# A change to a kernel

A Trainium2 kernel in raw Bass. Each change is traced through the code before it is run; then its result is given, and at the end why.

## The inputs

From the reference program:

~~~python
D_MODEL = 1024
BATCH = 1
SEQ = 256
DEPTH = 2
N_A_LAYERS = DEPTH // 2
N_B_LAYERS = DEPTH - N_A_LAYERS
D_RNN = D_MODEL
LRU_BLOCKS = 4
LRU_BLOCK_W = D_RNN // LRU_BLOCKS
CONV_W = 4
LRU_C = 8.0
N_HEADS = 8
HEAD_DIM = D_MODEL // N_HEADS
ROT_DIM = HEAD_DIM // 4
ROPE_THETA = 500000.0
MOBA_BLOCK = 256
MOBA_TOPK = 3
Q_CHUNK = 64
N_EXPERTS = 64
N_GROUPS = 8
TOPK_GROUPS = 4
TOPK_EXPERTS = 8
D_EXPERT = 256
D_SHARED = 256
ROUTED_SCALE = 2.5
MOE_ROW_BLOCK = 256
PLE_DIM = 256
DN_ALPHA = (2 * DEPTH) ** 0.25
DN_BETA = (8 * DEPTH) ** -0.25
LN_EPS = 1e-5
kernel_name = 'yoco_rglru_moba_moe_deepnorm'
~~~

The reference program's inputs, by name, type and shape:

~~~text
x: float32 [1, 256, 1024]
p: float32 [2, 1, 256, 256]
ln_g: float32 [2, 2, 1024]
ln_b: float32 [2, 2, 1024]
a_w_in: float32 [1, 1024, 2048]
a_b_in: float32 [1, 2048]
a_conv_w: float32 [1, 4, 1024]
a_conv_b: float32 [1, 1024]
a_gate_a_w: float32 [1, 4, 256, 256]
a_gate_a_b: float32 [1, 4, 256]
a_gate_i_w: float32 [1, 4, 256, 256]
a_gate_i_b: float32 [1, 4, 256]
a_lambda: float32 [1, 1024]
a_w_out: float32 [1, 1024, 1024]
kv_ln_g: float32 [1024]
kv_ln_b: float32 [1024]
w_kv: float32 [1024, 2048]
b_w_q: float32 [1, 1024, 1024]
b_w_o: float32 [1, 1024, 1024]
router_w: float32 [2, 1024, 64]
router_b: float32 [2, 64]
exp_w_gate: float32 [2, 64, 1024, 256]
exp_w_up: float32 [2, 64, 1024, 256]
exp_w_down: float32 [2, 64, 256, 1024]
sh_w_gate: float32 [2, 1024, 256]
sh_w_up: float32 [2, 1024, 256]
sh_w_down: float32 [2, 256, 1024]
ple_w: float32 [2, 256, 1024]
ple_gate_w: float32 [2, 1024, 1024]
~~~

## The kernel

This version passes the check below. Parts that the changes do not touch are left out, as marked.

~~~python
from contextlib import ExitStack
import numpy as np
import concourse.bass as bass
from concourse import mybir
F32 = mybir.dt.float32
F32R = mybir.dt.float32r
BF16 = mybir.dt.bfloat16
I32 = mybir.dt.int32
ALU = mybir.AluOpType
ACT = mybir.ActivationFunctionType
AX_X = mybir.AxisListType.X
P = 128
D = 1024
KC = D // P
T = 256
TC = T // P
HALF = 512
NH, DH = 8, 128
ROT = DH // 4
HR = ROT // 2
NE, NG, EPG = 64, 8, 8
TOPG, TOPE = 4, 8
DE = 256
FC = DE // P
ROUTED_SCALE = 2.5
PLE = 256
LAYERS = 2
ALPHA = float((2 * LAYERS) ** 0.25)
LN_EPS = 1e-5
KV_NORM = 2
LRU_C = 8.0
SCALE = float(DH) ** -0.5
CAP = 64
NJ = T // CAP
OVER = 32
NCOL = NJ * NE + 1
NOBLK = NJ * NE
TABLE = NE + OVER + 8
NITER_MIN = NE // 4
NITER_MAX = (NE + OVER) // 4
AWAY = 1000.0
UNIT = 2048
NUNITS = 18
EXPERT = 3 * UNIT
GU = KC * 2 * DE
C_ID, C_IOTA, C_ROPE = 0, P, P + CAP
C_QM = C_ROPE + TC * 2 * ROT
C_LT = C_QM + (NJ - 1) * NE
C_KK = C_LT + NG * NG
C_S1 = C_KK + 8
C_N = C_S1 + 1
V_BIN, V_CW, V_CB, V_GA, V_GI, V_LAM, V_KG, V_KB, V_N = 0, 16, 48, 56, 64, 72, 80, 88, 96
def build(nc, xt_d, x_d, pt_d, cst_d, cstb_d, chan_d, rows_d, tab_d, win_d, gates_d, wout_d, shared_d,
          router_d, experts_d, ple_d, pgate_d, wkv_d, wq_d, wo_d, out_d):
    ctx = ExitStack()
    with ctx:
        def sb(name, shape, dt=F32):
            return ctx.enter_context(nc.sbuf_tensor(name, shape, dt))
        def sem(name):
            return ctx.enter_context(nc.semaphore(name))
# ... lines 61 to 63 left out
        R = sb("scratch", [P, 3, KC, T])
        z_at, lnp_at, scratch_at = (base + i * TC * D * 4 for i in range(3))
        def split(name, shape, offset):
            return nc.alloc_sbuf_tensor_at(name, shape, F32R, offset=offset)
        W = sb("weights", [P, NUNITS, UNIT])
# ... lines 69 to 89 left out
        def cut(n):
            at[0] += n
            assert at[0] <= 3 * KC * T
            return flat[:, at[0] - n:at[0]]
        def cut_split(name, shape):
            n = int(np.prod(shape[1:]))
            at[0] += n
            return split(name, shape, scratch_at + (at[0] - n) * 4)
# ... lines 98 to 100 left out
        oh = cut_split("onehot", [P, TC, 2 * P])
        ohw = cut(TC * P).rearrange("p (c s) -> p c s", c=TC)
        sg = cut(DE)
        hh = cut(DE)
        hT = cut(DE).rearrange("p (f s) -> p f s", f=FC)
        ohT = cut_split("onehot_T", [P, T])
        y_hi = cut_split("y_hi", [P, D])
        y_lo = cut_split("y_lo", [P, D])
        wslot = sb("slot_weight", [P, 1])
        routw = flat[:, 4 * D:5 * D].rearrange("p (k e) -> p k e", k=KC)
        rt = flat[:, 5 * D:6 * D].rearrange("p (a c e) -> p a c e", a=8, c=TC)
        shT = R2[:, D:D + TC * DE].rearrange("p (f c s) -> p f c s", f=FC, c=TC)
        rankt = sb("rankt", [P, TC, NCOL])
        wgtt = sb("wgtt", [P, TC, NCOL])
        score, choice, cm, mrep, selm, w8 = (rt[:, i] for i in range(6))
        cmp2 = rt[:, 6:8]
# ... lines 117 to 132 left out
        PS = ctx.enter_context(nc.psum_tensor("ps", [P, 8, HALF], F32))
        ident = cst[:, C_ID:C_ID + P]
        iota = cst[:, C_IOTA:C_IOTA + CAP]
        small = sem("small_loaded")
        xt_in = sem("xT_loaded")
# ... lines 138 to 145 left out
        def S(name):
            if name not in names:
                names[name] = sem(name)
            return names[name]
        loaded_at, loads_of = {}, [0] * NUNITS
        def planned(name, u):
            loads_of[u] += 16
            loaded_at[name] = (u, loads_of[u])
            return u
        def E(s):
            return W[:, 3 * s:3 * s + 3, :].rearrange("p a n -> p (a n)")
# ... lines 157 to 183 left out
        def unit(name):
            return W[:, loaded_at[name][0], :]
        def kmajor(name):
            return unit(name).rearrange("p (k n) -> p k n", k=2)
        def arrived(eng, name):
            u, n = loaded_at[name]
            eng.wait_ge(unit_sem[u], n)
        def link(eng, s, counter, ins):
            counter[0] += 1
            ins.then_inc(s, 1)
            eng.wait_ge(s, counter[0])
        block = ctx.enter_context(nc.Block())
        @block.sync
        def _(sp):
            def load(name, src):
                sp.dma_start(unit(name), src).then_inc(unit_sem[loaded_at[name][0]], 16)
            def expert(L, s, e):
                sp.dma_start(E(s)[:, 0:GU], experts_d[L, e, :, 0:GU]).then_inc(S(f"gu{s // 2}_loaded_{L}"), 16)
                sp.dma_start(E(s)[:, GU:EXPERT], experts_d[L, e, :, GU:EXPERT]).then_inc(S(f"down{s // 2}_loaded_{L}"), 16)
# ... lines 203 to 219 left out
            expert(0, 1, 1)
            for i, u in enumerate(("sh2_0", "pg0_0", "pg1_0", "pg2_0")):
                sp.wait_ge(S("yb_mm"), 2 * i + 2)
                load(u, shared_d[0, 2] if i == 0 else pgate_d[0, i - 1])
# ... lines 224 to 226 left out
            def expert_loop(L):
                sp.wait_ge(S("table"), 1 * L + 1)
                n = sp.value_load(tab[0:1, L, 0, TABLE - 1:TABLE], min_val=NITER_MIN, max_val=NITER_MAX)
                with sp.Fori(1, n) as i:
                    for b in range(2):
                        es = [sp.value_load(tab[0:1, L, 1, bass.ds(i * 4 + 2 * b + s, 1)], min_val=0, max_val=NE - 1)
                              for s in range(2)]
                        sp.wait_ge(S(f"gu_mm_{L}"), i * 2 + (b - 1))
                        for s in range(2):
                            sp.dma_start(E(2 * b + s)[:, 0:GU],
                                         experts_d[L, bass.ds(es[s], 1), :, 0:GU].rearrange("a p n -> (a p) n")
                                         ).then_inc(S(f"gu{b}_loaded_{L}"), 16)
                        sp.wait_ge(S(f"down_mm_{L}"), i * 4 + (2 * b - 2))
                        for s in range(2):
                            sp.dma_start(E(2 * b + s)[:, GU:EXPERT],
                                         experts_d[L, bass.ds(es[s], 1), :, GU:EXPERT].rearrange("a p n -> (a p) n")
                                         ).then_inc(S(f"down{b}_loaded_{L}"), 16)
                last = sp.value_load(tab[0:1, L, 0, TABLE - 2:TABLE - 1], min_val=NITER_MIN - 1, max_val=NITER_MAX - 1)
                return n, last
            sp.wait_ge(S("shared_gu_mm"), TC)
            load("pg3_0", pgate_d[0, 3])
            load("ple_0", ple_d[0])
            sp.wait_ge(S("shared_down_mm"), 1)
            load("wk0", wkv_d[0, 0])
            n, last = expert_loop(0)
            sp.wait_ge(S("down_mm_0"), last * 4 + 2)
            for i in range(1, 4):
                load(f"wk{i}", wkv_d[0, i])
# ... lines 255 to 281 left out
            for c in range(TC):
                for h in range(2):
                    sp.wait_ge(S("x_out"), 4 + 2 * c + h + 1)
                    sp.dma_start(out_d[0, P * c:P * c + P, HALF * h:HALF * h + HALF],
                                 x_res[:, c, HALF * h:HALF * h + HALF]).then_inc(out_s, 16)
            sp.wait_ge(out_s, 16 * TC * 2)
        @block.tensor
        def _(pe):
            def mm(out, lhsT, rhs, first, last, shared_bank=False):
                return nc.tensor.matmul(out, lhsT, rhs, start=first, stop=last, skip_group_check=shared_bank)
            def bank(b, n=HALF):
                return PS[:, b, 0:n]
            pe.wait_ge(xt_in, 16)
            for b in range(KC):
# ... lines 296 to 300 left out
                for k in range(KC):
                    m = mm(bank(4 + b % 4, T), w[:, b % 2, k, :], xT[:, k, :], k == 0, k == KC - 1)
                m.then_inc(S("xb_mm"), 1)
            def gates(b):
# ... lines 305 to 311 left out
                for g in range(2):
                    w = unit(f"gates{g}").rearrange("p (n c d) -> p n c d", n=4, c=2)
                    for cc in range(2):
                        m = mm(PS[:, b % 4, g * T:g * T + T], w[:, n, cc, dc * P:dc * P + P],
                               xc[:, 2 * n + cc, :], cc == 0, cc == 1)
                m.then_inc(S("gate_mm"), 1)
            def y_block(b):
                if b % 2 == 0:
                    arrived(pe, f"win{4 + b // 2}")
                if b < 4:
                    pe.wait_ge(S("xb_out"), KC - 3 + b)
                else:
                    pe.wait_ge(S("gelu"), b - 3)
                w = unit(f"win{4 + b // 2}").rearrange("p (b k c) -> p b k c", b=2, k=KC)
                for k in range(KC):
                    m = mm(bank(4 + b % 4, T), w[:, b % 2, k, :], xT[:, k, :], k == 0, k == KC - 1)
                m.then_inc(S("yb_mm"), 1)
            for b in range(6):
# ... lines 330 to 334 left out
                y_block(b)
            pe.wait_ge(S("gate_out"), 2 * KC)
            for i in range(4):
                arrived(pe, f"wout{i}")
            pe.wait_ge(S("hy"), 1)
            for c in range(TC):
                for h in range(2):
                    for k in range(KC):
                        m = mm(bank(2 * c + h), yv[:, k, c * P:c * P + P],
                               kmajor(f"wout{k // 2}")[:, k % 2, h * HALF:h * HALF + HALF], k == 0, k == KC - 1)
                    m.then_inc(S("mix_mm"), 1)
            def transposes(src):
                for q in range(4):
                    for kk in range(2):
                        for c in range(TC):
                            k = 2 * q + kk
                            m = nc.tensor.transpose(PS[:, 4 + q, (2 * kk + c) * P:(2 * kk + c + 1) * P],
                                                    src[:, c, k * P:k * P + P], ident)
                    m.then_inc(S("xT_mm"), 1)
            def moe(L):
                pe.wait_ge(S("x1_out"), 4 * L + 2 * TC)
                transposes(x_res)
                for q in range(4):
                    pe.wait_ge(S("xT_out"), 4 * 3 * L + q + 1)
                pe.wait_ge(S("router_loaded"), 16 * (L + 1))
                for c in range(TC):
                    for k in range(KC):
                        m = mm(PS[:, 4, c * P:c * P + P], xT[:, k, c * P:c * P + P], routw[:, k, :], k == 0, k == KC - 1)
                m.then_inc(S("logit_mm"), 1)
                arrived(pe, f"sh0_{L}")
                arrived(pe, f"sh1_{L}")
                for c in range(TC):
                    for k in range(KC):
                        u = unit(f"sh{k // 4}_{L}").rearrange("p (k n) -> p k n", k=4)
                        m = mm(bank(5 + c), xT[:, k, c * P:c * P + P], u[:, k % 4, :], k == 0, k == KC - 1)
                    m.then_inc(S("shared_gu_mm"), 1)
                pe.wait_ge(S("picked"), 1 * L + 1)
                for c in range(TC):
                    for cc in range(c + 1):
                        mm(PS[:, 7, c * NE:c * NE + NE], upper_b if cc == c else ones_b, selb[:, cc, :],
                           cc == 0, cc == c)
                for cc in range(TC):
                    m = mm(PS[:, 7, TC * NE:TC * NE + NE], ones_b, selb[:, cc, :], cc == 0, cc == TC - 1)
                m.then_inc(S("rank_mm"), 1)
                pe.wait_ge(S("scored"), 1 * L + 1)
                for c in range(TC):
                    pe.wait_ge(S("shared_h"), 2 * L + c + 1)
                    for f in range(FC):
                        m = nc.tensor.transpose(PS[:, 4, (f * TC + c) * P:(f * TC + c + 1) * P],
                                                (sg, hh)[c][:, f * P:f * P + P], ident)
                    m.then_inc(S("shared_t_mm"), 1)
                pe.wait_ge(S("shared_t_out"), 1 * L + 1)
                arrived(pe, f"sh2_{L}")
                for c in range(TC):
                    for h in range(2):
                        for f in range(FC):
                            m = mm(bank(2 * c + h), shT[:, f, c, :],
                                   kmajor(f"sh2_{L}")[:, f, h * HALF:h * HALF + HALF], f == 0, False, True)
                m.then_inc(S("shared_down_mm"), 1)
                pe.wait_ge(S("over"), 1 * L + 1)
                mm(PS[0:1, 7, 256:256 + OVER], ovs[0:OVER, 0:1], ident[0:OVER, 0:OVER], True, True
                   ).then_inc(S("over_mm"), 1)
                def gather(q, bank_no):
                    for kk in range(2):
                        k = 2 * q + kk
                        for j, part in enumerate((x_hi, x_lo)):
                            for c in range(TC):
                                m = mm(PS[:, bank_no, kk * 2 * P:(kk + 1) * 2 * P], part[:, c, k * P:k * P + P],
                                       oh[:, c, :], j == 0 and c == 0, j == 1 and c == TC - 1)
                    m.then_inc(S(f"gather_mm_{L}"), 1)
                def scatter(last):
                    for c in range(TC):
                        for j, part in enumerate((y_hi, y_lo)):
                            for h in range(2):
                                m = mm(bank(2 * c + h), ohT[:, c * P:c * P + P], part[:, h * HALF:h * HALF + HALF],
                                       False, last and j == 1, True)
                    m.then_inc(S(f"scatter_mm_{L}"), 1)
                pe.wait_ge(S("x_split"), 2 * L + 2)
                pe.wait_ge(S(f"onehot_{L}"), 1)
                pe.wait_ge(S("table"), L + 1)
                for q in range(4):
                    gather(q, 4 + q)
                pe.sem_inc(S(f"turn_mm_{L}"), 1)
                n = pe.value_load(tab[0:1, L, 0, TABLE - 1:TABLE], min_val=NITER_MIN, max_val=NITER_MAX)
                with pe.Fori(0, n) as i:
                    for b in range(2):
                        g = i * 2 + b
                        pe.wait_ge(S(f"gu{b}_loaded_{L}"), i * 32 + 32)
                        if b == 0:
                            pe.wait_ge(S(f"gathered_{L}"), i * 4 + 4)
                        pe.wait_ge(S(f"hidden_{L}"), g + 1)
                        for k in range(KC):
                            for s in range(2):
                                m = mm(PS[s * CAP:s * CAP + CAP, 6, :], xg[:, k, b * P + s * CAP:b * P + s * CAP + CAP],
                                       E(2 * b + s)[:, k * 2 * DE:(k + 1) * 2 * DE], k == 0, k == KC - 1, True)
                        m.then_inc(S(f"gu_mm_{L}"), 1)
                        pe.wait_ge(S(f"y_out_{L}"), g * 2 + 2)
                        if b == 1:
                            pe.wait_ge(S(f"onehot_{L}"), i + 2)
                            gather(0, 4)
                            gather(1, 5)
                        pe.wait_ge(S(f"turned_{L}"), g + 1)
                        scatter(False)
                        if b == 1:
                            for q in (2, 3):
                                pe.wait_ge(S(f"gathered_{L}"), i * 4 + (3 + q))
                                gather(q, 2 + q)
                        pe.wait_ge(S(f"hidden_{L}"), g + 2)
                        for f in range(FC):
                            nc.tensor.transpose(PS[:, 7, f * P:f * P + P], hh[:, f * P:f * P + P], ident)
                        for c in range(TC):
                            m = nc.tensor.transpose(PS[:, 7, (2 + c) * P:(3 + c) * P], ohw[:, c, :], ident)
                        m.then_inc(S(f"turn_mm_{L}"), 1)
                        pe.wait_ge(S(f"down{b}_loaded_{L}"), i * 32 + 32)
                        pe.wait_ge(S(f"hidT_{L}"), g + 1)
                        if b == 1:
                            pe.wait_ge(S(f"gathered_{L}"), i * 4 + 8)
                        for h in range(2):
                            for f in range(FC):
                                for s in range(2):
                                    m = mm(PS[s * CAP:s * CAP + CAP, 4 + h, :], hT[:, f, s * CAP:s * CAP + CAP],
                                           E(2 * b + s)[:, GU + f * D + h * HALF:GU + f * D + h * HALF + HALF],
                                           f == 0, f == FC - 1, True)
                            m.then_inc(S(f"down_mm_{L}"), 1)
                pe.wait_ge(S(f"y_out_{L}"), n * 4 + 2)
                pe.wait_ge(S(f"turned_{L}"), n * 2 + 1)
                scatter(True)
            def ple(L):
                arrived(pe, f"ple_{L}")
                if L:
                    pe.wait_ge(S("ple_in_1"), 16)
                pe.wait_ge(S("moe_read"), 1 * L + 1)
                for t in range(TC * 2):
                    c, h = t // 2, t % 2
                    for k in range(2):
                        m = mm(bank(t), ptk[:, k, c * P:c * P + P],
                               kmajor(f"ple_{L}")[:, k, h * HALF:h * HALF + HALF], k == 0, k == 1)
                m.then_inc(S("ple_mm"), 1)
                pe.wait_ge(S("x2_out"), 4 * L + 2 * TC)
                transposes(x_res)
                for q in range(4):
                    pe.wait_ge(S("xT_out"), 4 * (3 * L + 1) + q + 1)
                    arrived(pe, f"pg{q}_{L}")
                for t in range(TC * 2):
                    c, h = t // 2, t % 2
                    for k in range(KC):
                        m = mm(bank(4 + t), xT[:, k, c * P:c * P + P],
                               kmajor(f"pg{k // 2}_{L}")[:, k % 2, h * HALF:h * HALF + HALF], k == 0, k == KC - 1)
                    m.then_inc(S("pgate_mm"), 1)
            moe(0)
            ple(0)
            pe.wait_ge(S("x_out"), TC * 2)
            transposes(x_res)
            pe.wait_ge(S("norm_z"), TC * (KV_NORM + 1))
            for q in range(4):
                for kk in range(2):
                    for c in range(TC):
                        k = 2 * q + kk
                        m = nc.tensor.transpose(PS[:, q, (2 * kk + c) * P:(2 * kk + c + 1) * P],
                                                z[:, c, k * P:k * P + P], ident)
                m.then_inc(S("hT_mm"), 1)
            for k in range(KC):
                pe.wait_ge(S("hT_out"), k + 1)
            def project(lhs, name, done, banks_free):
                for i in range(4):
                    arrived(pe, f"{name}{i}")
                for t in range(TC * 2):
                    c, h = t // 2, t % 2
                    if banks_free:
                        pe.wait_ge(S(banks_free), t + 1)
                    for k in range(KC):
                        m = mm(bank(4 + t), lhs[:, k, c * P:c * P + P],
                               kmajor(f"{name}{k // 2}")[:, k % 2, h * HALF:h * HALF + HALF], k == 0, k == KC - 1)
                    m.then_inc(S(done), 1)
            def head_transposes():
                for q in range(4):
                    for kk in range(2):
                        for c in range(TC):
                            m = nc.tensor.transpose(PS[:, q, (2 * kk + c) * P:(2 * kk + c + 1) * P],
                                                    tokm[:, c, (2 * q + kk) * P:(2 * q + kk + 1) * P], ident)
                    m.then_inc(S("heads_mm"), 1)
            for q in range(4):
                pe.wait_ge(S("xT_out"), 4 * 2 + q + 1)
            project(hkT, "wk", "k_mm", None)
            project(hkT, "wv", "v_mm", "k_rope")
            head_transposes()
            project(xT, "wq", "q_mm", "v_out")
            pe.wait_ge(S("q_rope"), 4)
            for q in range(4):
                pe.wait_ge(S("heads_out"), q + 1)
            head_transposes()
            for q in range(4):
                pe.wait_ge(S("heads_out"), 4 + q + 1)
            def head_scores(h):
                b = 4 + h % 2
                if h >= 2:
                    pe.wait_ge(S("exped"), h - 1)
                mm(PS[:, b, 0:P], qT[:, h, 0:P], kT[:, h, 0:P], True, False, True)
                mm(PS[:, b, 0:P], ident_b, causal_b, False, True, True)
                mm(PS[:, b, P:3 * P], qT[:, h, P:T], kT[:, h, :], True, False, True)
                mm(PS[:, b, 2 * P:3 * P], ident_b, causal_b, False, True, True).then_inc(S("score_mm"), 1)
            def head_turn(h):
                b = 6 + h % 2
                pe.wait_ge(S("probs"), h + 1)
                if h >= 2:
                    pe.wait_ge(S("probT_out"), h - 1)
                for j in range(3):
                    m = nc.tensor.transpose(PS[:, b, j * P:j * P + P], prob[:, h % 2, j * P:j * P + P], ident)
                m.then_inc(S("probT_mm"), 1)
            def head_values(h):
                b, o = (h // 2) % 2, (h % 2) * T
                pe.wait_ge(S("probT_out"), h + 1)
                if h >= 4 and h % 2 == 0:
                    pe.wait_ge(S("oT_out"), h // 2 - 1)
                mm(PS[:, b, o:o + T], vt[:, 0, h * P:h * P + P], prT[:, h % 2, 0:T], True, False, True)
                mm(PS[:, b, o + P:o + T], vt[:, 1, h * P:h * P + P], prT[:, h % 2, T:3 * P], False, True, True
                   ).then_inc(S("value_mm"), 1)
            for i in range(NH + 2):
# ... lines 553 to 561 left out
            for c in range(TC):
                for h in range(2):
                    for k in range(KC):
                        m = mm(bank(2 * c + h), oT[:, k, c * P:c * P + P],
                               kmajor(f"wo{k // 2}")[:, k % 2, h * HALF:h * HALF + HALF], k == 0, k == KC - 1)
                    m.then_inc(S("mix_mm"), 1)
            moe(1)
            ple(1)
        @block.scalar
        def _(act):
            def a(out, in_, f, **kw):
                return nc.scalar.activation(out, in_, f, **kw)
# ... lines 574 to 578 left out
            def load_norm(n):
                act.dma_start(lnp[:, :, :], rows_d[2 * n * D:2 * (n + 1) * D].rearrange("(a l e) -> a l e", a=1, l=2)
                              .broadcast_to([P, 2, D])).then_inc(S("norm_loaded"), 16)
# ... lines 582 to 611 left out
            def norm(q):
                for c in range(TC):
                    act.wait_ge(S("norm_var"), TC * q + c + 1)
                    a(lnv[:, c, 0:1], mv[:, c, 1:2], ACT.Sqrt, bias=eps[:, 0:1]).then_inc(S("norm_sd"), 1)
                    act.wait_ge(S("norm_rstd"), TC * q + c + 1)
                    a(z[:, c, :], (x_res if q == KV_NORM else z)[:, c, :], ACT.Identity, scale=lnv[:, c, 1:2],
                      bias=lnv[:, c, 2:3]).then_inc(S("norm_z"), 1)
            def even_banks(dst, name, n, first_bank=4):
                for q in (0, 2):
                    act.wait_ge(S(f"{name}_mm"), 4 * n + q + 1)
                    if q:
                        act.wait_ge(S(f"{name}_out"), 4 * n + q)
                    a(dst[:, 2 * q:2 * q + 2, :].rearrange("p k t -> p (k t)"), PS[:, first_bank + q, :], ACT.Copy
                      ).then_inc(S(f"{name}_out"), 1)
            def moe(L):
# ... lines 627 to 633 left out
                for c in range(TC):
                    act.wait_ge(S("shared_gu_mm"), 2 * L + c + 1)
                    a((sg, hh)[c], PS[:, 5 + c, 0:DE], ACT.Silu).then_inc(S("shared_silu"), 1)
                def gathered(q, bank_no):
                    a(xg[:, 2 * q:2 * q + 2, :].rearrange("p k s -> p (k s)"), PS[:, bank_no, :], ACT.Copy
                      ).then_inc(S(f"gathered_{L}"), 1)
# ... lines 640 to 644 left out
                with act.Fori(0, n) as i:
                    for b in range(2):
                        g = i * 2 + b
                        act.wait_ge(S(f"gu_mm_{L}"), g + 1)
                        act.wait_ge(S(f"hidden_{L}"), g + 1)
                        a(sg, PS[:, 6, 0:DE], ACT.Silu).then_inc(S(f"silu_{L}"), 1)
                        if b == 1:
                            for q in range(4):
# ... lines 653 to 655 left out
                        for h in range(2):
                            act.wait_ge(S(f"down_mm_{L}"), g * 2 + h + 1)
                            a(y_hi[:, h * HALF:h * HALF + HALF], PS[:, 4 + h, :], ACT.Copy, scale=wslot[:, 0:1]
                              ).then_inc(S(f"y_hi_{L}"), 1)
                load_norm(2 * L + 1)
            def ple(L):
                norm(3 * L + 1)
                even_banks(xT, "xT", 3 * L + 1)
                if L == 0:
                    load_norm(2)
                    act.wait_ge(S("ple_mm"), 1)
                    act.dma_start(ptk[:, :, :], pt_d[:, 1]).then_inc(S("ple_in_1"), 16)
                for t in range(TC * 2):
                    act.wait_ge(S("pgate_mm"), 4 * L + t + 1)
                    a(z[:, t // 2, (t % 2) * HALF:(t % 2) * HALF + HALF], PS[:, 4 + t, :], ACT.Sigmoid
                      ).then_inc(S("pgate"), 1)
            moe(0)
# ... lines 673 to 679 left out
            def copy_heads(done, mm_done):
                for t in range(TC * 2):
                    act.wait_ge(S(mm_done), t + 1)
                    a(tokm[:, t // 2, (t % 2) * HALF:(t % 2) * HALF + HALF], PS[:, 4 + t, :], ACT.Copy
                      ).then_inc(S(done), 1)
            act.wait_ge(S("hT_mm"), 4)
            copy_heads("k_copied", "k_mm")
            for t in range(TC * 2):
                act.wait_ge(S("v_mm"), t + 1)
                a(vt[:, t // 2, (t % 2) * HALF:(t % 2) * HALF + HALF], PS[:, 4 + t, :], ACT.Copy
                  ).then_inc(S("v_out"), 1)
            even_banks(kT, "heads", 0, 0)
# ... lines 692 to 694 left out
            def turned(h):
                act.wait_ge(S("probT_mm"), h + 1)
                if h >= 2:
                    act.wait_ge(S("value_mm"), h - 1)
                a(prT[:, h % 2, :], PS[:, 6 + h % 2, 0:3 * P], ACT.Copy).then_inc(S("probT_out"), 1)
            def heads_done(j):
                act.wait_ge(S("value_mm"), 2 * j + 2)
                a(oT[:, 2 * j:2 * j + 2, :].rearrange("p k t -> p (k t)"), PS[:, j % 2, :], ACT.Copy
                  ).then_inc(S("oT_out"), 1)
            for i in range(NH + 3):
# ... lines 705 to 712 left out
                if 1 <= i <= NH:
                    turned(i - 1)
                if i >= 3 and i % 2 == 1:
                    heads_done((i - 3) // 2)
            act.dma_start(routw, router_d).then_inc(S("router_loaded"), 16)
# ... lines 718 to 720 left out
        def _(pool):
            nc.gpsimd.memset(pads[:, :, 0:3], 0.0).then_inc(S("pads0"), 1)
            nc.gpsimd.memset(eps[:, :], LN_EPS).then_inc(S("pads0"), 1)
            nc.gpsimd.memset(onesr[:, :], 1.0).then_inc(S("pads0"), 1)
            nc.gpsimd.memset(rankt[:, :, NOBLK:NCOL], -AWAY).then_inc(S("pads0"), 1)
            nc.gpsimd.memset(wgtt[:, :, NOBLK:NCOL], 0.0).then_inc(S("pads0"), 1)
            pool.wait_ge(S("pads0"), 5)
            nc.gpsimd.memset(ovs[:, 2:4], 0.0).then_inc(zero_ok, 1)
            def moe(L):
                pool.wait_ge(S("x_split"), 2 * L + 1)
                nc.gpsimd.tensor_tensor(x_lo[:, :, :], x_res[:, :, :], x_hi[:, :, :].bitcast(F32), ALU.subtract
                                        ).then_inc(S("x_split"), 1)
                pool.wait_ge(S("table"), L + 1)
                for part in (y_hi, y_lo):
                    nc.gpsimd.memset(part[:, :].bitcast(F32), 0.0).then_inc(S(f"y_out_{L}"), 1)
                nc.gpsimd.memset(ohT[:, :].bitcast(F32), 0.0).then_inc(S(f"turned_{L}"), 1)
            moe(0)
            moe(1)
        @block.vector
        def _(dve):
            count = [0]
            def step(ins):
                link(dve, chain, count, ins)
# ... lines 744 to 791 left out
            def norm_stats(c, src):
                for h in range(2):
                    ins = v.bn_stats(stats[:, c, h, :], src[:, c, h * HALF:h * HALF + HALF])
                step(ins)
                v.bn_aggr(mv[:, c, :], stats[:, c, :, :].rearrange("p a b -> p (a b)")).then_inc(S("norm_var"), 1)
            def norm_scale(q, c):
                dve.wait_ge(S("norm_sd"), TC * q + c + 1)
                step(v.reciprocal(lnv[:, c, 1:2], lnv[:, c, 0:1]))
                v.scalar_tensor_tensor(lnv[:, c, 2:3], mv[:, c, 0:1], -1.0, lnv[:, c, 1:2], ALU.mult, ALU.mult
                                       ).then_inc(S("norm_rstd"), 1)
            def norm_gain(q, n, out):
                dve.wait_ge(S("norm_loaded"), 16 * (n + 1))
                for c in range(TC):
                    dve.wait_ge(S("norm_z"), TC * q + c + 1)
                    for h in range(2):
                        hs = slice(h * HALF, h * HALF + HALF)
                        v.tensor_tensor(x_res[:, c, hs], z[:, c, hs], lnp[:, 0, hs], ALU.mult).then_inc(chain, 1)
                        count[0] += 1
                    for h in range(2):
                        hs = slice(h * HALF, h * HALF + HALF)
                        dve.wait_ge(chain, count[0] - 1 + h)
                        v.tensor_tensor(x_res[:, c, hs], x_res[:, c, hs], lnp[:, 1, hs], ALU.add).then_inc(S(out), 1)
            def residual(c, h):
                hs = slice(h * HALF, h * HALF + HALF)
                return v.scalar_tensor_tensor(z[:, c, hs], x_res[:, c, hs], ALPHA, PS[:, 2 * c + h, :], ALU.mult, ALU.add)
            def norm1(L):
                for c in range(TC):
                    for h in range(2):
                        dve.wait_ge(S("mix_mm"), 4 * L + 2 * c + h + 1 if L else 4)
                        ins = residual(c, h)
                    step(ins)
                    norm_stats(c, z)
                for c in range(TC):
                    norm_scale(3 * L, c)
                norm_gain(3 * L, 2 * L, "x1_out")
            def odd_banks(dst, name, n, first_bank=4):
                for q in (1, 3):
                    dve.wait_ge(S(f"{name}_mm"), 4 * n + q + 1)
                    dve.wait_ge(S(f"{name}_out"), 4 * n + q)
                    v.tensor_copy(dst[:, 2 * q:2 * q + 2, :].rearrange("p k t -> p (k t)"), PS[:, first_bank + q, :]
                                  ).then_inc(S(f"{name}_out"), 1)
            def moe(L):
# ... lines 834 to 843 left out
                for c in range(TC):
                    mine = gs[:, c, :].unsqueeze(2).broadcast_to([P, NG, NG])
                    other = gs[:, c, :].unsqueeze(1).broadcast_to([P, NG, NG])
                    v.tensor_tensor(cmp2[:, 0, c, :].rearrange("p (a b) -> p a b", a=NG), other, mine, ALU.is_gt)
                    ins = v.tensor_tensor(cmp2[:, 1, c, :].rearrange("p (a b) -> p a b", a=NG), other, mine, ALU.is_equal)
                step(ins)
                step(v.tensor_tensor(cmp2[:, 1], cmp2[:, 1], cst[:, C_LT:C_LT + NE].unsqueeze(1).broadcast_to([P, TC, NE]),
# ... lines 851 to 861 left out
                for c in range(TC):
                    ins = v.max(top8[:, c, :], cm[:, c, :])
                step(ins)
                for c in range(TC):
                    ins = v.match_replace(mrep[:, c, :], top8[:, c, :], cm[:, c, :], -3e38)
                step(ins)
                step(v.tensor_tensor(selm, mrep, cm, ALU.not_equal))
                v.tensor_copy(selb[:, :, :], selm).then_inc(S("picked"), 1)
                step(v.tensor_tensor(w8, selm, score, ALU.mult))
                step(v.tensor_reduce(wsum[:, :, 0:1].rearrange("p c o -> p (c o)"), w8, AX_X, ALU.add))
                step(v.reciprocal(wsum[:, :, 1], wsum[:, :, 0]))
                for c in range(TC):
                    ins = v.tensor_scalar(w8[:, c, :], w8[:, c, :], wsum[:, c, 1:2], ROUTED_SCALE, ALU.mult, ALU.mult)
                step(ins)
                for c in range(TC):
                    ins = v.tensor_copy(wgtt[:, c, 0:NOBLK].rearrange("p (j e) -> p j e", j=NJ),
                                        w8[:, c, :].unsqueeze(1).broadcast_to([P, NJ, NE]))
                step(ins)
                for c in range(TC):
                    dve.wait_ge(S("shared_silu"), 2 * L + c + 1)
                    hid = (sg, hh)[c]
                    v.tensor_tensor(hid, hid, PS[:, 5 + c, DE:2 * DE], ALU.mult).then_inc(S("shared_h"), 1)
                dve.wait_ge(S("rank_mm"), 1 * L + 1)
                for j in range(1, NJ):
                    ins = v.tensor_scalar(ovr[:, 0, (j - 1) * NE:j * NE], PS[:, 7, TC * NE:TC * NE + NE],
                                          CAP * j + 0.5, None, ALU.is_gt)
                step(v.scalar_tensor_tensor(mrep, PS[:, 7, 0:TC * NE].rearrange("p (c e) -> p c e", c=TC), AWAY, selm,
                                            ALU.add, ALU.mult))
                for j in range(NJ):
                    v.tensor_scalar(rankt[:, :, j * NE:(j + 1) * NE], mrep, -AWAY - CAP * j, None, ALU.add)
                step(v.tensor_tensor_scan(ovr[:, 1, :], onesr[:, :], ovr[:, 0, :], 0.0, ALU.mult, ALU.add))
                step(v.scalar_tensor_tensor(ovr[:, 2, :], ovr[:, 1, :], cst[:, C_S1:C_S1 + 1], ovr[:, 0, :],
                                            ALU.is_equal, ALU.mult))
                step(v.scalar_tensor_tensor(ovr[:, 2, :], ovr[:, 2, :], 1.0, cst[:, C_QM:C_QM + (NJ - 1) * NE],
                                            ALU.mult, ALU.mult, accum_out=ovs[:, 0:1]))
                v.tensor_scalar(cm[:, 0, 0:8], cst[:, C_KK:C_KK + 8], ovr[:, 1, (NJ - 1) * NE - 1:(NJ - 1) * NE], None,
                                ALU.is_lt).then_inc(S("over"), 1)
                dve.wait_ge(S("over"), 1 * L + 1)
                step(v.tensor_reduce(ovs[:, 1:2], cm[:, 0, 0:8], AX_X, ALU.add))
                v.tensor_scalar(tab[0:1, L, 0, TABLE - 1:TABLE], ovs[0:1, 1:2], float(NITER_MIN), None, ALU.add)
                v.tensor_scalar(tab[0:1, L, 0, TABLE - 2:TABLE - 1], ovs[0:1, 1:2], float(NITER_MIN - 1), None, ALU.add)
                dve.wait_ge(S("shared_t_mm"), 2 * L + TC)
                v.tensor_copy(shT.rearrange("p f c s -> p (f c s)"), PS[:, 4, :]).then_inc(S("shared_t_out"), 1)
                dve.wait_ge(S("over_mm"), 1 * L + 1)
                step(v.tensor_scalar(tab[0:1, L, 0, NE:NE + OVER], PS[0:1, 7, 256:256 + OVER], float(NOBLK), None, ALU.add))
                v.tensor_scalar(tab[0:1, L, 1, NE:NE + OVER], tab[0:1, L, 0, NE:NE + OVER], NE - 1, None,
                                ALU.bitwise_and).then_inc(S("table"), 1)
                def onehot(cols):
                    for s in range(4):
                        for c in range(TC):
                            ins = v.tensor_scalar(oh[:, c, s * CAP:s * CAP + CAP], iota, rankt[:, c, bass.ds(cols[s], 1)],
                                                  None, ALU.is_equal)
                    ins.then_inc(S(f"onehot_{L}"), 1)
                onehot(range(4))
                dve.sem_inc(S(f"hidden_{L}"), 1)
                dve.wait_ge(S("table"), 1 * L + 1)
                n = dve.value_load(tab[0:1, L, 0, TABLE - 1:TABLE], min_val=NITER_MIN, max_val=NITER_MAX)
                def column(at):
                    return dve.value_load(tab[0:1, L, 0, bass.ds(at, 1)], min_val=0, max_val=NOBLK)
                with dve.Fori(0, n) as i:
                    for b in range(2):
                        g = i * 2 + b
                        if b == 0:
                            cols = [column(i * 4 + (4 + s)) for s in range(4)]
                            dve.wait_ge(S(f"gather_mm_{L}"), i * 4 + 4)
                            onehot(cols)
                        cols = [column(i * 4 + (2 * b + s)) for s in range(2)]
                        dve.wait_ge(S(f"turn_mm_{L}"), g + 1)
                        for s in range(2):
                            for c in range(TC):
                                v.tensor_scalar(ohw[:, c, s * CAP:s * CAP + CAP], iota, rankt[:, c, bass.ds(cols[s], 1)],
                                                wgtt[:, c, bass.ds(cols[s], 1)], ALU.is_equal, ALU.mult)
                        dve.wait_ge(S(f"silu_{L}"), g + 1)
                        v.tensor_tensor(hh, sg, PS[:, 6, DE:2 * DE], ALU.mult).then_inc(S(f"hidden_{L}"), 1)
                        dve.wait_ge(S(f"turn_mm_{L}"), g + 2)
                        v.tensor_copy(hT.rearrange("p f s -> p (f s)"), PS[:, 7, 0:DE]).then_inc(S(f"hidT_{L}"), 1)
                        v.tensor_reduce(wslot[:, 0:1], PS[:, 7, DE:DE + T], AX_X, ALU.max)
                        v.tensor_scalar(ohT[:, :], PS[:, 7, DE:DE + T], 0.0, None, ALU.is_gt
                                        ).then_inc(S(f"turned_{L}"), 1)
                        for h in range(2):
                            hs = slice(h * HALF, h * HALF + HALF)
                            dve.wait_ge(S(f"y_hi_{L}"), g * 2 + h + 1)
                            v.scalar_tensor_tensor(y_lo[:, hs], PS[:, 4 + h, :], wslot[:, 0:1], y_hi[:, hs].bitcast(F32),
                                                   ALU.mult, ALU.subtract).then_inc(S(f"y_out_{L}"), 1)
                return n
            def ple(L, n):
                norm2(L, n)
                odd_banks(xT, "xT", 3 * L + 1)
                for t in range(TC * 2):
                    c, hs = t // 2, slice((t % 2) * HALF, (t % 2) * HALF + HALF)
                    dve.wait_ge(S("pgate"), 4 * L + t + 1)
                    step(v.tensor_tensor(z[:, c, hs], z[:, c, hs], PS[:, t, :], ALU.mult))
                    v.tensor_tensor(x_res[:, c, hs], x_res[:, c, hs], z[:, c, hs], ALU.add).then_inc(S("x_out"), 1)
            def norm2(L, n):
                dve.wait_ge(S(f"scatter_mm_{L}"), n * 2 + 1)
                for c in range(TC):
                    for h in range(2):
                        ins = residual(c, h)
                ins.then_inc(S("moe_read"), 1)
                dve.wait_ge(S("moe_read"), L + 1)
                for c in range(TC):
                    norm_stats(c, z)
                for c in range(TC):
                    norm_scale(3 * L + 1, c)
                norm_gain(3 * L + 1, 2 * L + 1, "x2_out")
            dve.wait_ge(x_in, 16)
            n = moe(0)
            ple(0, n)
            dve.wait_ge(S("x_out"), TC * 2)
            for c in range(TC):
                norm_stats(c, x_res)
            for c in range(TC):
                norm_scale(KV_NORM, c)
            odd_banks(xT, "xT", 2)
            def rope(copied, done):
                for t in range(TC * 2):
                    c, hs = t // 2, slice((t % 2) * HALF, (t % 2) * HALF + HALF)
                    src = PS[:, 4 + t, :].rearrange("p (h d) -> p h d", d=DH)
                    dst = tokm[:, c, hs].rearrange("p (h d) -> p h d", d=DH)
                    tb = cst[:, C_ROPE + c * 2 * ROT:C_ROPE + (c + 1) * 2 * ROT]
                    cc = tb[:, 0:ROT].unsqueeze(1).broadcast_to([P, 4, ROT])
                    s_neg = tb[:, ROT:ROT + HR].unsqueeze(1).broadcast_to([P, 4, HR])
                    s_pos = tb[:, ROT + HR:2 * ROT].unsqueeze(1).broadcast_to([P, 4, HR])
                    if t:
                        dve.wait_ge(S(done), t)
                    dve.wait_ge(S(copied), t + 1)
                    v.tensor_tensor(ropet[:, 0], src[:, :, 0:ROT], cc, ALU.mult)
                    v.tensor_tensor(ropet[:, 1, :, 0:HR], src[:, :, HR:ROT], s_neg, ALU.mult)
                    step(v.tensor_tensor(ropet[:, 1, :, HR:ROT], src[:, :, 0:HR], s_pos, ALU.mult))
                    v.tensor_tensor(dst[:, :, 0:ROT], ropet[:, 0], ropet[:, 1], ALU.add).then_inc(S(done), 1)
            rope("k_copied", "k_rope")
            odd_banks(kT, "heads", 0, 0)
            rope("q_copied", "q_rope")
            odd_banks(qT, "heads", 1, 0)
            def probs(h):
                dve.wait_ge(S("exped"), h + 1)
                step(v.reciprocal(mxs[:, h, :, 3], mxs[:, h, :, 2]))
                v.tensor_scalar(prob[:, h % 2, 0:P], prob[:, h % 2, 0:P], mxs[:, h, 0, 3:4], None, ALU.mult)
                v.tensor_scalar(prob[:, h % 2, P:3 * P], prob[:, h % 2, P:3 * P], mxs[:, h, 1, 3:4], None, ALU.mult
                                ).then_inc(S("probs"), 1)
            for i in range(NH + 1):
                if i < NH:
                    dve.wait_ge(S("score_mm"), i + 1)
                    v.tensor_reduce(mxs[:, i, 0, 0:1], PS[:, 4 + i % 2, 0:P], AX_X, ALU.max)
                    step(v.tensor_reduce(mxs[:, i, 1, 0:1], PS[:, 4 + i % 2, P:3 * P], AX_X, ALU.max))
                    v.tensor_scalar(mxs[:, i, :, 1], mxs[:, i, :, 0], -SCALE, None, ALU.mult).then_inc(S("negmax"), 1)
                if i >= 1:
                    probs(i - 1)
            n = moe(1)
            ple(1, n)
def constants():
    c = np.zeros((P, C_N), np.float32)
    p = np.arange(P)
    c[:, C_ID:C_ID + P] = np.eye(P)
    c[:, C_IOTA:C_IOTA + CAP] = np.arange(CAP)
    inv = np.float32(500000.0) ** (-np.arange(0, ROT, 2, dtype=np.float32) / np.float32(ROT))
    ang = np.arange(T, dtype=np.float32)[:, None] * inv[None, :]
    cos, sin = np.cos(ang), np.sin(ang)
    rope = np.concatenate([cos, cos, -sin, sin], axis=1).reshape(TC, P, 2 * ROT).transpose(1, 0, 2)
    c[:, C_ROPE:C_ROPE + TC * 2 * ROT] = rope.reshape(P, -1)
    c[:, C_QM:C_QM + (NJ - 1) * NE] = np.arange(NE, NJ * NE) - NOBLK
    g = np.arange(NG)
    c[:, C_LT:C_LT + NG * NG] = (g[None, :] < g[:, None]).reshape(-1)
    c[:, C_KK:C_KK + 8] = 4 * np.arange(8)
    c[:, C_S1] = 1 + p
# ... lines 1027 to 1031 left out
def kernel(x, p, ln_g, ln_b, a_w_in, a_b_in, a_conv_w, a_conv_b, a_gate_a_w, a_gate_a_b, a_gate_i_w,
# ... lines 1033 to 1036 left out
    def chunks(w):
        w = np.asarray(w)
        return w.reshape(-1, P, w.shape[-1]).transpose(1, 0, 2)
    def units(w):
        return chunks(w).reshape(P, -1, UNIT).transpose(1, 0, 2)
    def channels(*vs):
        return np.concatenate([np.asarray(v).reshape(-1, P).T for v in vs], axis=1)
    def tokens(a):
        return chunks(a)
# ... lines 1046 to 1050 left out
    experts = np.empty((LAYERS, NE, P, EXPERT), np.float32)
    gu = experts[..., :GU].reshape(LAYERS, NE, P, KC, 2, DE)
    gu[..., 0, :] = wg.reshape(LAYERS, NE, KC, P, DE).transpose(0, 1, 3, 2, 4)
    gu[..., 1, :] = wu.reshape(LAYERS, NE, KC, P, DE).transpose(0, 1, 3, 2, 4)
    experts[..., GU:].reshape(LAYERS, NE, P, FC, D)[...] = wd.reshape(LAYERS, NE, FC, P, D).transpose(0, 1, 3, 2, 4)
    shared = np.stack([np.concatenate([
# ... lines 1057 to 1075 left out
    }
    nc = bacc.Bacc("TRN2", target_bir_lowering=False, num_devices=1, dynamic_dma_scratch_size=1024)
    arrays, args = {}, []
    for name, v in feeds.items():
        v = np.ascontiguousarray(v)
        arrays[f"in_{name}"] = v
        args.append(nc.dram_tensor(f"in_{name}", v.shape, mybir.dt.from_np(v.dtype), kind="ExternalInput").ap())
    args.append(nc.dram_tensor("out", (1, T, D), F32, kind="ExternalOutput").ap())
# ... lines 1084 to 1087 left out
~~~

## The check

Each version is built for the chip and then run in the instruction-level simulator with its race detector on. The run must end, and the outputs must be finite and agree with the reference within bounds. A version can fail by a data race, a semaphore race, a deadlock, NaN or inf, wrong values, a read of memory that it has not written, or a refusal by the build. The simulator fills memory that was never written with NaN and refuses most reads of bytes that still belong to an earlier tile.

## Change 1, to the kernel above

~~~diff
--- before.py
+++ after.py
@@ -402,12 +402,11 @@
                                 m = mm(PS[:, bank_no, kk * 2 * P:(kk + 1) * 2 * P], part[:, c, k * P:k * P + P],
                                        oh[:, c, :], j == 0 and c == 0, j == 1 and c == TC - 1)
                     m.then_inc(S(f"gather_mm_{L}"), 1)
-                def scatter(last):
-                    for c in range(TC):
-                        for j, part in enumerate((y_hi, y_lo)):
-                            for h in range(2):
-                                m = mm(bank(2 * c + h), ohT[:, c * P:c * P + P], part[:, h * HALF:h * HALF + HALF],
-                                       False, last and j == 1, True)
+                def scatter(c, last):
+                    for j, part in enumerate((y_hi, y_lo)):
+                        for h in range(2):
+                            m = mm(bank(2 * c + h), ohT[:, c * P:c * P + P], part[:, h * HALF:h * HALF + HALF],
+                                   False, last and j == 1, True)
                     m.then_inc(S(f"scatter_mm_{L}"), 1)
                 pe.wait_ge(S("x_split"), 2 * L + 2)
                 pe.wait_ge(S(f"onehot_{L}"), 1)
@@ -434,14 +433,17 @@
                             gather(0, 4)
                             gather(1, 5)
                         pe.wait_ge(S(f"turned_{L}"), g + 1)
-                        scatter(False)
+                        scatter(0, False)
                         if b == 1:
                             for q in (2, 3):
                                 pe.wait_ge(S(f"gathered_{L}"), i * 4 + (3 + q))
                                 gather(q, 2 + q)
                         pe.wait_ge(S(f"hidden_{L}"), g + 2)
                         for f in range(FC):
-                            nc.tensor.transpose(PS[:, 7, f * P:f * P + P], hh[:, f * P:f * P + P], ident)
+                            m = nc.tensor.transpose(PS[:, 7, f * P:f * P + P], hh[:, f * P:f * P + P], ident)
+                        m.then_inc(S(f"turn_h_{L}"), 1)
+                        scatter(1, False)
+                        pe.wait_ge(S(f"weighted_{L}"), g + 1)
                         for c in range(TC):
                             m = nc.tensor.transpose(PS[:, 7, (2 + c) * P:(3 + c) * P], ohw[:, c, :], ident)
                         m.then_inc(S(f"turn_mm_{L}"), 1)
@@ -458,7 +460,8 @@
                             m.then_inc(S(f"down_mm_{L}"), 1)
                 pe.wait_ge(S(f"y_out_{L}"), n * 4 + 2)
                 pe.wait_ge(S(f"turned_{L}"), n * 2 + 1)
-                scatter(True)
+                for c in range(TC):
+                    scatter(c, True)
             def ple(L):
                 arrived(pe, f"ple_{L}")
                 if L:
@@ -929,12 +932,15 @@
                         dve.wait_ge(S(f"turn_mm_{L}"), g + 1)
                         for s in range(2):
                             for c in range(TC):
-                                v.tensor_scalar(ohw[:, c, s * CAP:s * CAP + CAP], iota, rankt[:, c, bass.ds(cols[s], 1)],
-                                                wgtt[:, c, bass.ds(cols[s], 1)], ALU.is_equal, ALU.mult)
+                                ins = v.tensor_scalar(ohw[:, c, s * CAP:s * CAP + CAP], iota,
+                                                      rankt[:, c, bass.ds(cols[s], 1)],
+                                                      wgtt[:, c, bass.ds(cols[s], 1)], ALU.is_equal, ALU.mult)
+                        ins.then_inc(S(f"weighted_{L}"), 1)
                         dve.wait_ge(S(f"silu_{L}"), g + 1)
                         v.tensor_tensor(hh, sg, PS[:, 6, DE:2 * DE], ALU.mult).then_inc(S(f"hidden_{L}"), 1)
+                        dve.wait_ge(S(f"turn_h_{L}"), g + 1)
+                        v.tensor_copy(hT.rearrange("p f s -> p (f s)"), PS[:, 7, 0:DE]).then_inc(S(f"hidT_{L}"), 1)
                         dve.wait_ge(S(f"turn_mm_{L}"), g + 2)
-                        v.tensor_copy(hT.rearrange("p f s -> p (f s)"), PS[:, 7, 0:DE]).then_inc(S(f"hidT_{L}"), 1)
                         v.tensor_reduce(wslot[:, 0:1], PS[:, 7, DE:DE + T], AX_X, ALU.max)
                         v.tensor_scalar(ohT[:, :], PS[:, 7, DE:DE + T], 0.0, None, ALU.is_gt
                                         ).then_inc(S(f"turned_{L}"), 1)
@@ -953,7 +959,7 @@
                     step(v.tensor_tensor(z[:, c, hs], z[:, c, hs], PS[:, t, :], ALU.mult))
                     v.tensor_tensor(x_res[:, c, hs], x_res[:, c, hs], z[:, c, hs], ALU.add).then_inc(S("x_out"), 1)
             def norm2(L, n):
-                dve.wait_ge(S(f"scatter_mm_{L}"), n * 2 + 1)
+                dve.wait_ge(S(f"scatter_mm_{L}"), n * 4 + 2)
                 for c in range(TC):
                     for h in range(2):
                         ins = residual(c, h)
~~~

### Trace

1. The hunks in order.
- Hunk 1: `scatter(last)` becomes `scatter(c, last)`. A call writes banks `2*c` and `2*c+1`, reads `ohT[:, c*P:c*P+P]`, `y_hi`, `y_lo`, and increments `scatter_mm_{L}`.
- Hunk 2: PE calls `scatter(0, False)` at the old place. The `hh` transposes into `PS[:, 7, 0:256]` increment a new `turn_h_{L}`. Then come `scatter(1, False)`, a wait on a new `weighted_{L} >= g + 1`, and the `ohw` transposes into `PS[:, 7, 256:512]`, which increment `turn_mm_{L}`.
- Hunk 3: the final scatter is two calls.
- Hunk 4: the last `ohw` write on DVE increments `weighted_{L}`. The `hT` copy out of `PS[:, 7, 0:DE]` waits for `turn_h >= g + 1` and now stands before the `turn_mm >= g + 2` wait.
- Hunk 5: `norm2` waits for `scatter_mm >= n * 4 + 2`.

2. Does the `scatter_mm` count agree? Each half-trip `g` makes two increments, so each trip `i` makes four, and the tail adds two. With `n = 16` the total is 66, and `16 * 4 + 2 = 66`. All increments come from PE matmuls, and the Trainium skill, "TensorE: Matmul & The Clock Gate", states that matmuls start and end in program order. The value 66 therefore means that both final scatters are done, and the semaphore is separate per layer.

3. Is the accumulation in banks 0 to 3 unchanged? The shared down matmuls open each bank with `f == 0`. Every scatter has `start=False`. Each bank still receives `y_hi` then `y_lo` once per half-trip, and `last and j == 1` still marks one last matmul per bank. Between `scatter(0)` and `scatter(1)` PE writes `gather(q, 2 + q)` for q = 2, 3, that is banks 4 and 5, and bank 7. None of these clears bits in banks 2 or 3.

4. Can the moved `scatter(1, False)` read overwritten operands? It reads `ohT[:, 128:256]`, `y_hi` and `y_lo` of half-trip `g - 1`.
- The reads follow `y_out >= g * 2 + 2` and `turned >= g + 1`, waited earlier on PE. For g = 0 these are the three GpSimd memsets.
- DVE rewrites `ohT` after `dve.wait_ge(S(f"turn_mm_{L}"), g + 2)`. That increment sits on an `ohw` transpose that follows `scatter(1)` on PE, so the rewrite is ordered.
- ACT rewrites `y_hi` after `down_mm >= g * 2 + h + 1`, later still on PE, and `y_lo` follows the `y_hi` semaphore.
This suspicion closes on the `turn_mm` wait.

5. Do the new semaphores count correctly and avoid a cycle? For g = 0: PE's `sem_inc` sets `turn_mm` to 1. DVE writes `ohw` and raises `weighted` to 1, then waits `silu >= 1` and raises `hidden` from 1 to 2. PE passes `hidden >= 2`, transposes `hh` (`turn_h` = 1), scatters, passes `weighted >= 1`, transposes `ohw` (`turn_mm` = 2). DVE passes `turn_h >= 1`, copies (`hidT` = 1), passes `turn_mm >= 2`, and raises `turned` to 2. For g = 15 the values are `weighted` 16, `hidden` 17, `turn_h` 16, `turn_mm` 17. For g = 31 they are 32, 33, 32, 33, and the tail waits `turned >= 33`, which one memset plus 32 increments give. Each new semaphore has one incrementing engine and one increment per half-trip. No wait depends on a later instruction of its own engine. The two names per layer add four semaphores; the total cannot be formed because some `S(...)` calls are left out.

6. What orders the `hT` copy against PE's writes to bank 7? Before the change the copy followed `turn_mm >= g + 2`, so all four transposes into bank 7 had finished. Now the two engines run as follows for g = 0.
- PE: `transpose(PS[:, 7, f * P:f * P + P], hh...)` twice, `turn_h` = 1; four matmuls of `scatter(1)`; `wait_ge(weighted, 1)`; `transpose(PS[:, 7, (2 + c) * P:(3 + c) * P], ohw...)` twice.
- DVE: `wait_ge(turn_h, 1)`; `tensor_copy(hT, PS[:, 7, 0:DE])`, `hidT` = 1; `wait_ge(turn_mm, 2)`.

The `weighted` increment comes from the `ohw` write, which DVE issues before the `hh` product and so before the copy. It carries no news of the copy. `hidden >= g + 2`, which PE waits earlier, is raised by the `hh` product, also before the copy. The only increment that follows the copy before DVE's `turn_mm` wait is `hidT`, and PE waits for it in `pe.wait_ge(S(f"hidT_{L}"), g + 1)`, after the `ohw` transposes. In the other direction, DVE waits for `turn_mm >= g + 2` only after the copy. Neither side waits for the other.

7. Do the two accesses collide? The copy reads fp32 columns 0 to 255 of bank 7, bytes 0 to 1023, on partitions 0 to 127. The transposes write columns 256 to 511, bytes 1024 to 2047, of the same bank on the same four quadrants. The bytes are disjoint. The Trainium skill, "PSUM — Partial Sum Buffer", states that a TensorE write and a VectorE read in one bank and quadrant at once raise a collision error even on disjoint columns, and that PSUM must be guarded by bank, not by address. The four 512-column scatter matmuls delay the transposes and may hide the overlap in time, but they order nothing. The pair is an unordered PE write and DVE read in bank 7, on every half-trip from g = 0 of layer 0 to g = 2n − 1 of layer 1.

8. The remaining accesses to bank 7 and `hT`.
- The `hh` transposes of half-trip `g` overwrite what DVE read in `g - 1`. PE first waits `hidT >= g` in the earlier half-trip and `turned >= g + 1` in this one, the latter raised by DVE's last read of that bank.
- At g = 0 DVE's earlier read of `PS[0:1, 7, 256:256 + OVER]` is linked by `step` before the `table` increment that PE waits for.
- The copy overwrites `hT`, which the down matmuls of `g - 1` read. Those precede the `hh` transposes on PE, so `turn_h >= g + 1` covers them.
- DVE rewrites `ohw` after `turn_mm >= g + 1`, still raised by the transposes that read it.

9. Operand legality. No operand type, shape or engine is new; the matmuls and transposes keep their access patterns. `then_inc` is added to a transpose and a `tensor_scalar`, both engine instructions. ACT's `gathered` waits are in lines left out; they are not guessed at, and the gathers they concern keep their position and banks.

10. Weighing. Counts agree, no cycle forms, accumulation holds, and the SBUF operands of the moved scatter stay ordered. One fault stands: `tensor_copy(hT, PS[:, 7, 0:DE])` on DVE and the `ohw` transposes into `PS[:, 7, 256:512]` on PE share bank 7 with no semaphore path between them. The missing order is certain on every schedule, and the check counts a PSUM bank conflict as a data race. The remaining doubt is whether the detector reports disjoint columns when the scatter keeps the two apart in time. The forecast is a data race in bank 7, met in the first half-trip of layer 0's expert loop.

Verdict before the run: it fails with a data race (chance of passing: 27 in 100).

### Result

The version failed with a data race.

~~~text
PsumBankConflict: PSUM bank conflict (core 0): DVE READ(ps) and the earlier PE WRITE(ps) both use PSUM bank 7, partitions 0-31, and nothing orders them: the earlier instruction is PE instruction #318 and engine DVE is only synchronized with PE instructions through #312.
Prior Instruction I-858 :  PE Matmult out=[dt.float32@ps_set+3968:[[4096, 128], [1, 128]]] in=[dt.float32@cst_set:[[585, 128], [1, 128]], dt.float32@scratch_set+2688:[[6144, 128], [1, 128]]] start_tensor_calc=True stop_tensor_calc=True is_transpose=True tile_size=(128, 128) tile_position=(0, 0)  update:S[turn_mm_0]++1
Current Instruction I-2763 : DVE TensorCopy wait:S[turn_h_0]>=R[DVE_tmp_2725] out=[dt.float32@scratch_set+3328:[[6144, 128], [1, 256]]] in=[dt.float32@ps_set+3584:[[4096, 128], [1, 256]]]  update:S[hidT_0]++1
~~~

## Trying a fix

Steps 6 and 7 found this. DVE's `TensorCopy`, released by `turn_h_0`, reads bank 7 from 3584; PE #318, raising `turn_mm_0`, is the `c = 1` `ohw` transpose at 3968. DVE is synchronized only through #312. PE needs the `hidT` wait before the `ohw` transposes.

~~~diff
--- before.py
+++ after.py
@@ -445,9 +445,9 @@
                         scatter(1, False)
                         pe.wait_ge(S(f"weighted_{L}"), g + 1)
+                        pe.wait_ge(S(f"hidT_{L}"), g + 1)
                         for c in range(TC):
                             m = nc.tensor.transpose(PS[:, 7, (2 + c) * P:(3 + c) * P], ohw[:, c, :], ident)
                         m.then_inc(S(f"turn_mm_{L}"), 1)
                         pe.wait_ge(S(f"down{b}_loaded_{L}"), i * 32 + 32)
-                        pe.wait_ge(S(f"hidT_{L}"), g + 1)
                         if b == 1:
                             pe.wait_ge(S(f"gathered_{L}"), i * 4 + 8)
~~~

The moved wait puts both `ohw` transposes after the copy, and `turn_mm` already puts DVE's next reads after them. The down matmuls still follow `hidT` in PE order. No cycle forms: the copy needs only `turn_h`, raised earlier on PE. Counts stay the same, and the next `turn_h` increment still follows the copy. A second fault hidden behind the first remains possible, but none shows in the printed lines, so a pass is likely. Chance of passing: 90 in 100.

The patched version passed the check.

The run confirms the moved wait; the version was not run on a chip. The patch cures the fault: PE starts the `ohw` transposes only after the `hT` copy. It gives up the overlap of that copy with these transposes, while `scatter(1, False)` may still run beside the copy. "PE needs the `hidT` wait" is one way: giving the two pairs of transposes different banks would also part these accesses, but the loop and the gathers before it use all eight banks, so the moved pair would also have to be ordered with the other accesses to its new bank.

## Why change 1 failed

The rule is in the message and in the Trainium skill, "PSUM — Partial Sum Buffer": two engines may not use one bank and quadrant at once, even on disjoint columns. A chip would raise a collision error and could return wrong data if the two overlap in time (not run). Before the change the copy stood after `turn_mm >= g + 2`, and that wait protected it.

The trace in hindsight. Steps 6 and 7 decided it and hold. The result settles step 10's doubt: the detector reports disjoint columns of one bank, on missing order alone. The message names layer 0 but prints no trip. The patched version keeps the `n * 4 + 2` count and the moved scatter, and its pass agrees with steps 2 to 5. Steps 5 and 9 met left-out lines (the semaphore total, ACT's `gathered` waits) and did not guess.

To carry over. When a PSUM read is moved to an earlier wait, list every access of another engine to the same bank and quadrant that the old wait covered, on other columns too. Each must be ordered with the read by a semaphore, or the two must use different banks or different quadrants.
